# A change to a kernel

A Trainium2 kernel in raw Bass. Each change is traced through the code before it is run; then its result is given, and at the end why.

## The inputs

From the reference program:

~~~python
D_MODEL = 1024
BATCH = 1
SEQ = 512
DEPTH = 1
DEC_BATCH = 8
DEC_SEQ = 4
PAST_LEN = 4096
PAGE_SIZE = 128
ML_HEADS = 4
ML_DK = 128
ML_DV = 128
GLA_HEADS = 4
GLA_DK = 64
GLA_DV = 128
GLA_RANK = 16
GLA_TAU = 16.0
MIX_WIDTH = ML_HEADS * ML_DV + GLA_HEADS * GLA_DV
CHUNK = 64
N_MEM = 256
XA_HEADS = 4
XA_DH = D_MODEL // XA_HEADS
D_FF = 2816
EPS = 1e-6
IN_SIZES = (ML_HEADS * ML_DK, ML_HEADS * ML_DK, ML_HEADS * ML_DV, ML_HEADS, ML_HEADS, ML_HEADS * ML_DV,
            GLA_HEADS * GLA_DK, GLA_HEADS * GLA_DK, GLA_HEADS * GLA_DV, GLA_RANK, GLA_HEADS * GLA_DV)
D_IN = sum(IN_SIZES)
kernel_name = 'hymba_mlstm_gla_macaron_memxattn_step'
~~~

The reference program's inputs, by name, type and shape:

~~~text
x_prompt: float32 [1, 512, 1024]
x_sample: float32 [8, 4, 1024]
mem_prompt: float32 [1, 256, 1024]
cache_mem_k: float32 [1, 8, 256, 4, 256]
cache_mem_v: float32 [1, 8, 256, 4, 256]
state_mlstm_c: float32 [1, 8, 4, 128, 128]
state_mlstm_n: float32 [1, 8, 4, 128]
state_mlstm_m: float32 [1, 8, 4]
state_gla_s: float32 [1, 8, 4, 64, 128]
ffn1_norm_g: float32 [1, 1024]
ffn1_w_gate: float32 [1, 1024, 2816]
ffn1_w_up: float32 [1, 1024, 2816]
ffn1_w_down: float32 [1, 2816, 1024]
mix_norm_g: float32 [1, 1024]
w_in: float32 [1, 1024, 3608]
mlstm_b_i: float32 [1, 4]
mlstm_b_f: float32 [1, 4]
mlstm_out_g: float32 [1, 512]
gla_w_a2: float32 [1, 16, 256]
gla_b_a: float32 [1, 256]
gla_out_g: float32 [1, 512]
w_out: float32 [1, 1024, 1024]
xattn_norm_g: float32 [1, 1024]
mem_norm_g: float32 [1, 1024]
xattn_w_q: float32 [1, 1024, 1024]
xattn_w_k: float32 [1, 1024, 1024]
xattn_w_v: float32 [1, 1024, 1024]
xattn_w_o: float32 [1, 1024, 1024]
ffn2_norm_g: float32 [1, 1024]
ffn2_w_gate: float32 [1, 1024, 2816]
ffn2_w_up: float32 [1, 1024, 2816]
ffn2_w_down: float32 [1, 2816, 1024]
final_norm_g: float32 [1024]
~~~

## The kernel

This version passes the check below. Parts that the changes do not touch are left out, as marked.

~~~python
import concourse.bass as bass
from concourse import mybir
from contextlib import ExitStack
D = 1024
ND = D // 128
TP, B, TS = 512, 8, 4
NS = B * TS
T = TP + NS
HT = T // 2
FF = 2816
NF = FF // 128
H, DK, DV, GK = 4, 128, 128, 64
L = 128
NC = TP // L
# ... lines 15 to 19 left out
Z_GA, Z_GATE, Z_GQ, Z_GK, Z_GV, Z_MQ, Z_MK, Z_MV, Z_MO, Z_GG, NZ = 0, 1, 2, 4, 6, 10, 14, 18, 22, 26, 30
COL_MQ, COL_MI, COL_MF, COL_MO, COL_GQ, COL_GA, COL_GG = 0, 1536, 1540, 1544, 2056, 3080, 3096
C_ID, C_ONE, C_LEVEL, C_CAUSAL = 0, 128, 256, 256 + (LEVELS + 1) * 64
C_RESTART = C_CAUSAL + 128
# ... lines 24 to 27 left out
LOG_EXP = "natural_log_exp_and_others"
# ... lines 29 to 31 left out
def build(nc, a, o):
    ctx = ExitStack()
    with ctx:
        sems = {}
        def sem(name):
            if name not in sems:
                sems[name] = ctx.enter_context(nc.semaphore(name))
            return sems[name]
# ... lines 40 to 46 left out
        def at(name, shape, offset, dt=F32):
# ... lines 48 to 50 left out
            assert offset + size <= END, name
# ... lines 52 to 61 left out
        assert p <= AT_W
# ... lines 63 to 90 left out
        gate_b, p = at("gate_b", [64, 1], p)
        m0, p = at("m0", [H, B], p)
        scan_in, p = at("scan_in", [H, 3, B, TS + 1], p)
# ... lines 94 to 105 left out
        xp_nat, p = at("xp_nat", [128, NC, D], p)
        xs_nat, p = at("xs_nat", [NS, D], p)
        gain_rows, p = at("gain_rows", [N_GAIN, 128], p)
        x_junk, p = at("x_junk", [128, D], p)
        assert p <= AT_W
# ... lines 111 to 116 stand in the diff
        lv_qk = []
        p = AT_H + NZ * T * 4
        for n in range(2):
            t_, p = at(f"lv_qk{n}", [128, 4, TP], p)
            lv_qk.append(t_)
        assert p <= AT_H + NZ * T * 4 + 8 * T * 4
        lv_e, p = at("lv_e", [128, 2, T], AT_SQ)
        lv_acc, p = at("lv_acc", [128, NC, H, 64], p)
        assert p <= AT_SQ + 6 * T * 4
# ... lines 126 to 131 left out
        ew, p = at("ew", [128, H, L], p)
# ... lines 133 to 144 left out
        assert p <= AT_H
        v_s, kw_s, gk_s, gv_s = v1_tok[:, 0, :], kw_tok[:, 0, :], gk_tok[:, 0, :], gv_tok[:, 0, :]
        ew_s, p_s, p_heads = ew[:, 0, 0:NS], ew[:, 1, 0:NS], pw[:, 0, :]
        ys = ew[:, 2:4, :].rearrange("p a (h t) -> p (a h) t", h=H)
# ... lines 149 to 153 left out
        assert p <= AT_SQ + 2 * T * 4
        y_tok, p = at("ym_tok", [128, 2 * H, L], AT_SQ + 3 * T * 4)
        assert p <= AT_SQ + 5 * T * 4
        p = AT_H + NZ * T * 4 + 8 * T * 4 + 2 * T * 4
# ... lines 158 to 161 left out
        gla_ring, p = at("gla_ring", [128, 2, B, DV], AT_H + (NZ + R_B) * T * 4)
        s_nrow, p = at("s_nrow", [NS, DK], p)
        assert p <= AT_H + (NZ + 10) * T * 4
        q_row, p = at("q_row", [128, H, T // 2], AT_H)
        assert p <= AT_H + Z_GQ * T * 4
        y_hi, _ = at("y_hi", [128, 2 * H, T], AT_H + Z_MK * T * 4, F32R)
        y_lo, _ = at("y_lo", [128, 2 * H, T], AT_H + Z_GV * T * 4, F32R)
        assert Z_MQ == Z_GV + H and Z_MV == Z_MK + H
        mem_hi, p = at("mem_hi", [128, ND, MEM], AT_H + Z_MO * T * 4, F32R)
        mem_lo, p = at("mem_lo", [128, ND, MEM], p, F32R)
        assert p <= AT_H + NZ * T * 4
        mem_nat, p = at("mem_nat", [128, 2, D], AT_H + Z_GQ * T * 4)
        assert p <= AT_H + Z_GV * T * 4
        mem_sq, p = at("mem_sq", [128, D], AT_H)
        assert p <= AT_H + Z_GQ * T * 4
# ... lines 177 to 182 left out
        assert p <= AT_H + Z_MK * T * 4 and after_xq + 4 * D * 4 <= AT_H + NZ * T * 4
        kT = []
        p = AT_H + NZ * T * 4
# ... lines 186 to 190 left out
        kv += [at("kv4", [128, 2, D], AT_H + NZ * T * 4)[0], at("kv5", [128, 2, D], AT_H + Z_MK * T * 4)[0],
# ... lines 192 to 195 left out
        assert p <= AT_W
        yf, p = at("yf", [128, ND, T], AT_H)
        yf_tok, p = at("yf_tok", [128, NC + 1, D], p)
        assert p <= AT_W
        ps = ctx.enter_context(nc.psum_tensor("ps", [128, 8, 512], F32))
        gg_sig = [sq[0], sig[0], sq[1], sig[1]]
        S_DECAY = 7
        S_DIFF = [9 + 2 * n for n in range(LEVELS + 1)]
        S_QK = [k + 1 for k in S_DIFF]
# ... lines 205 to 210 stand in the diff
        restart = const[:, C_RESTART:C_RESTART + T]
        s_causal = own_causal[:, 0:NS]
        own = own_causal[:, NS:NS + B]
        s_level = own_causal[:, NS + B:].rearrange("p (n t) -> p n t", n=3)
        def level_mask(n):
# ... lines 216 to 225 left out
        def by_head(bank, n=L):
# ... lines 227 to 235 left out
        U_IN, B_IN = U_DN1 + 3 * ND, B_N2 + 1
        assert B_IN % 4 == 2
        U_OUT, B_OUT = U_IN + NZ, B_IN + NZ
# ... lines 239 to 245 left out
        U_KV, B_KV = U_OUT + ND, (B_N3 + 1, B_N3 + 2, B_N3 + 5, B_N3 + 6)
# ... lines 247 to 262 left out
        DN_K = [(0, 8), (8, 15), (15, 22)]
# ... lines 264 to 267 left out
        def _(sp):
# ... lines 269 to 287 left out
            def load_down(n, u0):
                with sp.Fori(0, 2) as i:
                    for k in range(12):
                        lo, hi = DN_K[k % 3]
# ... lines 292 to 300 left out
            sp.wait_ge(lo_done, U_IN + 1 - 3)
# ... lines 302 to 304 left out
            sp.dma_start(gate_unit[:, :, 32:32 + H], w_in[:, :, COL_MF:COL_MF + H])\
              .then_inc(raw_ready[(U_IN + 1) % 4], 16)
# ... lines 307 to 318 left out
        def _(pool):
            steps = [0]
            def link(ins):
                steps[0] += 1
                ins.then_inc(sem("pool_chain"), 1)
                pool.wait_ge(sem("pool_chain"), steps[0])
# ... lines 325 to 328 left out
            pool.dma_start(gate_b[0:H, :], a["mlstm_b_i"].rearrange("a h -> h a")).then_inc(sem("small_in"), 16)
            pool.dma_start(gate_b[32:32 + H, :], a["mlstm_b_f"].rearrange("a h -> h a")).then_inc(sem("small_in"), 16)
            pool.dma_start(m0[:, :], a["state_mlstm_m"][0].rearrange("b h -> h b"),
                           allow_slow_non_contiguous=True).then_inc(sem("small_in"), 16)
            pool.wait_ge(sem("evac"), B_IN)
# ... lines 334 to 341 left out
            pool.wait_ge(sem("pe_unit"), U_IN + NZ)
# ... lines 343 to 345 left out
            pool.wait_ge(sem("levels_done"), 1)
# ... lines 347 to 376 left out
                pool.wait_ge(sem("evac"), B_UPD[n] + 1)
# ... lines 378 to 393 left out
            pool.wait_ge(sem("pe_unit"), U_OUT + ND)
            load_cache(a["cache_mem_k"], 0, K_BUF[0])
            pool.wait_ge(sem("evac"), B_KV[1] + 1)
            pool.dma_start(mem_k_out, mem_k_nat[:, :, :]).then_inc(sem("k_stored"), 16)
            pool.wait_ge(sem("pe_unit"), U_KV + 16)
            for b in (1, 2):
                load_cache(a["cache_mem_k"], b, K_BUF[b])
            pool.wait_ge(sem("evac"), B_KV[3] + 1)
# ... lines 402 to 427 left out
        def _(act):
            raw_ready = [sem(f"raw_ready{n}") for n in range(4)]
            pe_unit, evac = sem("pe_unit"), sem("evac")
            steps = [0]
            def link(ins):
                steps[0] += 1
                ins.then_inc(sem("act_chain"), 1)
                act.wait_ge(sem("act_chain"), steps[0])
            def split(u0, i=0, per=0):
                act.wait_ge(raw_ready[u0 % 4], 16 * (u0 // 4 + 1) + i * (4 * per))
                if u0 >= 2:
                    act.wait_ge(pe_unit, i * per + (u0 - 1))
                act.activation(w_hi[u0 % 2][:, :], raw[u0 % 4][:, :], ACT.Copy).then_inc(sem("hi_done"), 1)
# ... lines 441 to 445 left out
            def norm_inverse(g, buf):
                act.preload_act_table_set(LOG_EXP)
                act.wait_ge(sem("norm_mm"), g + 1)
                act.activation(halves(sig[0][:, :]), pair(buf), ACT.Ln, bias=EPS, scale=1.0 / D).then_inc(evac, 1)
                act.wait_ge(evac, buf + 1)
                act.activation(rinv[:, :], sig[0][:, :], ACT.Exp, scale=-0.5).then_inc(sem("norm_inv"), 1)
# ... lines 452 to 489 left out
            def ffn_up(n, u0, b0):
                act.preload_act_table(ACT.Sigmoid)
                with act.Fori(0, NF // 2) as i:
                    for k in range(4):
                        j = k // 2
                        if k % 2 == 0:
                            split(u0 + k + 2, i, 4)
                            act.wait_ge(evac, i * 4 + (b0 + k + 1))
                            act.activation(sig[j][:, :], sq[j][:, :], ACT.Sigmoid).then_inc(sem("sig_done"), 1)
                        else:
                            split(u0 + k + 2, i, 4)
# ... lines 501 to 507 left out
            def ffn_down(u0, b0, r0, gain):
                for k in range(24):
                    if k == 23 and gain is not None:
                        split(u0 + k + 2)
                    if k % 3 == 2:
                        block_done(k // 3, b0, r0, gain)
                    if k < (23 if gain is not None else 22):
                        split(u0 + k + 2)
            def residual(u0, bufs, r0, gain, beside):
                for k in range(ND):
                    if k == ND - 1:
                        split(u0 + k + 2)
                    block_done(k, bufs[k] - k, r0, gain)
                    if k < ND - 1:
                        split(u0 + k + 2)
                    beside(k)
            def beside_w_out(k):
# ... lines 525 to 529 left out
                if k == 2:
                    link(act.activation(mem_r[:, 1, :], mem_r[:, 0, :], ACT.Ln, bias=EPS, scale=1.0 / D))
                    link(act.activation(mem_r[:, 0, :], mem_r[:, 1, :], ACT.Exp, scale=-0.5))
                if k in (3, 5):
# ... lines 534 to 536 left out
                    for d in range(4):
                        act.activation(mem_hi[:, 4 * n + d, :], ps[:, q + d // 2, MEM * (d % 2):MEM * (d % 2) + MEM],
                                       ACT.Copy, scale=gains[:, G_MEM + 4 * n + d:G_MEM + 4 * n + d + 1])\
                           .then_inc(sem("mem_hi_done"), 1)
            def kv_evac(n):
# ... lines 542 to 544 left out
                act.activation(dst[:, 0, cols], ps[:, q, :], ACT.Copy, scale=mem_r[:, 0, 0:1])
                act.activation(dst[:, 1, cols], ps[:, q + 1, :], ACT.Copy, scale=mem_r[:, 0, 1:2]).then_inc(evac, 1)
# ... lines 547 to 553 left out
            norm_inverse(1, B_N2)
            def level_exp(n):
                act.wait_ge(sem("lv_diff"), n)
                link(act.activation(lv_e[:, :, :], lv_e[:, :, :], ACT.Abs))
                act.activation(lv_e[:, :, :], lv_e[:, :, :], ACT.Exp, scale=-1.0 / TAU).then_inc(sem("lv_exp"), 1)
# ... lines 559 to 564 stand in the diff
                if k == S_DECAY:
                    act.wait_ge(sem("y_decay"), 1)
                    link(act.activation(lv_e[:, :, :], decay[:, :, :], ACT.Abs))
                    link(act.activation(lv_e[:, :, :], lv_e[:, :, :], ACT.Exp, scale=-1.0))
                    act.activation(lv_e[:, :, :], lv_e[:, :, :], ACT.Ln, bias=1.0).then_inc(sem("log_decay"), 1)
                if k in S_DIFF:
                    level_exp(S_DIFF.index(k) + 1)
                if k == S_SUM:
                    act.wait_ge(sem("lv_qk"), LEVELS + 1)
                    act.activation(lv_e[:, :, :], decay[:, :, :], ACT.Exp, scale=1.0 / TAU).then_inc(sem("in_exp"), 1)
# ... lines 575 to 603 stand in the diff
                    act.wait_ge(sem("cols_made"), 1)
                for h in range(H):
                    ins = act.activation(kw_tok[:, h, :], ps[:, 4, h * DK:(h + 1) * DK], ACT.Copy,
                                         scale=cols[:, c, 1, h:h + 1])
                ins.then_inc(sem("kw_done"), 1)
# ... lines 609 to 625 left out
            def chunk_scales(c):
                act.wait_ge(sem("ssr_done"), c + 1)
                link(act.activation(rstd[:, :], ss8[:, :], ACT.Ln, bias=EPS, scale=1.0 / DV))
                act.activation(rstd[:, :], rstd[:, :], ACT.Exp, scale=-0.5).then_inc(sem("rstd_done"), 1)
                act.wait_ge(sem("rstd_done"), c + 1)
                for h in range(H):
                    ins = act.activation(y_tok[:, H + h, :], ps[:, 2, h * DV:(h + 1) * DV], ACT.Copy,
                                         scale=rstd[:, H + h:H + h + 1])
# ... lines 634 to 637 left out
            def sample_copies():
# ... lines 639 to 641 left out
                for r in range(2):
                    ins = act.activation(gk_s[:, 64 * r:64 * r + 64], ps[:, 6, 256 + 64 * r:320 + 64 * r], ACT.Copy,
                                         scale=of_half[:, r:r + 1])
                ins.then_inc(sem("gk_done"), 1)
                act.wait_ge(sem("w_arg"), NC + 1)
# ... lines 647 to 653 stand in the diff
                chunk_squares(c)
                chunk_scales(c)
                if c + 1 < NC:
                    weights_exp(c + 1)
                    key_tokens(c + 1)
# ... lines 659 to 667 left out
            link(act.activation(rstd[:, 0:2], ss8[:, 0:2], ACT.Ln, bias=EPS, scale=1.0 / DV))
            act.activation(rstd[:, 0:2], rstd[:, 0:2], ACT.Exp, scale=-0.5).then_inc(sem("rstd_done"), 1)
            act.wait_ge(sem("rstd_done"), NC + 1)
            act.activation(y_tok[:, 1, :], ps[:, 4, 0:DV], ACT.Copy, scale=rstd[:, 1:2]).then_inc(sem("y_gla"), 1)
            act.wait_ge(sem("y_gated"), 2 * NC + 1)
            act.activation(y_hi[:, :, TP:T], ys, ACT.Copy).then_inc(sem("ym_hi"), 1)
            residual(U_OUT, OUT_BUF, 8, None, beside_w_out)
            for u in range(16):
                if u == 2:
                    norm_inverse(2, B_N3)
                if u < 13:
                    split(U_KV + u + 2)
# ... lines 680 to 683 left out
                if u >= 13:
                    split(U_KV + u + 2)
# ... lines 686 to 692 left out
            with act.Fori(0, 2) as i:
                for k in range(4):
                    split(U_XQ + k + 2, i, 4)
            def exp_rows(n_mx, heads, scores, dst):
                for h in range(heads):
                    ins = act.activation(dst(h), scores(h), ACT.Exp, bias=xmx[:, h:h + 1], scale=1.0 / 16,
# ... lines 699 to 754 left out
        def _(dve):
            pe_unit, evac = sem("pe_unit"), sem("evac")
            steps = [0]
            def link(ins):
                steps[0] += 1
                ins.then_inc(sem("dve_chain"), 1)
                dve.wait_ge(sem("dve_chain"), steps[0])
            def split(u0, i=0, per=0):
                dve.wait_ge(sem("hi_done"), i * per + (u0 + 1))
                dve.tensor_tensor(w_lo[u0 % 2][:, :], raw[u0 % 4][:, :], w_hi[u0 % 2][:, :].bitcast(F32),
                                  ALU.subtract).then_inc(sem("lo_done"), 1)
            def add_square(r):
# ... lines 767 to 770 left out
                else:
                    dve.wait_ge(sem("acc_done"), r)
                    dve.tensor_tensor(acc[:, :], acc[:, :], sq[r % 2][:, :], ALU.add).then_inc(sem("acc_done"), 1)
            def norm_lo(g, gain, d):
                hi, lo = (xn2_hi, xn2_lo) if gain == G_FFN2 else (xn_hi, xn_lo)
# ... lines 776 to 801 left out
            def ffn_up(n, u0, b0):
                p0 = NF * n
                with dve.Fori(0, NF // 2) as i:
                    for k in range(4):
# ... lines 806 to 811 left out
                        else:
# ... lines 813 to 825 left out
                            dve.tensor_tensor((h_lo, h2_lo)[n][:, fb, :].rearrange("p a t -> p (a t)"), hf[j][:, :],
                                              (h_hi, h2_hi)[n][:, fb, :].bitcast(F32).rearrange("p a t -> p (a t)"),
                                              ALU.subtract).then_inc(sem("hl_done"), 1)
            def add_block(d, buf, scale):
                dve.scalar_tensor_tensor(out=halves(x[:, d, :].rearrange("p a t -> p (a t)")), in0=pair(buf),
                                         scalar=scale, in1=halves(x[:, d, :].rearrange("p a t -> p (a t)")),
                                         op0=ALU.mult, op1=ALU.add).then_inc(evac, 1)
# ... lines 833 to 871 left out
            def row(r, lo=0, hi=T):
                return rows[:, r, lo:hi]
            def by_chunk(r):
                return rows[:, r, 0:TP].rearrange("p (c t) -> p c t", c=NC)
            def by_seq(r):
                return rows[:, r, TP:T].rearrange("p (b t) -> p b t", b=B)
            def make_decay():
                dve.wait_ge(sem("log_decay"), 1)
                link(dve.scalar_tensor_tensor(out=lv_e[:, :, :], in0=decay[:, :, :], scalar=0.0, in1=lv_e[:, :, :],
                                              op0=ALU.min, op1=ALU.subtract))
                for n in range(2):
                    ins = dve.tensor_tensor_scan(decay[:, n, :], restart, lv_e[:, n, :], 0.0, ALU.mult, ALU.add)
                link(ins)
            def level_diff(n):
# ... lines 886 to 888 left out
                if half <= 16:
                    dst = lv_e[:, :, :].rearrange("p f t -> p (f t)").rearrange("p (b t) -> p b t", t=2 * half)
                    src = decay[:, :, :].rearrange("p f t -> p (f t)").rearrange("p (b t) -> p b t", t=2 * half)
                    dve.tensor_tensor(dst, src, src[:, :, half - 1:half].broadcast_to(list(src.shape)),
                                      ALU.subtract).then_inc(sem("lv_diff"), 1)
                else:
                    dst = lv_e[:, :, 0:TP].rearrange("p f (b t) -> p f b t", t=2 * half)
                    src = decay[:, :, 0:TP].rearrange("p f (b t) -> p f b t", t=2 * half)
                    dve.tensor_tensor(dst, src, src[:, :, :, half - 1:half].broadcast_to(list(src.shape)),
                                      ALU.subtract).then_inc(sem("lv_diff"), 1)
            def level_qk(n):
# ... lines 900 to 902 left out
                if n <= 2:
                    dve.tensor_tensor(s_lv[:, n - 1, 0, :, :], z[:, Z_GQ:Z_GQ + 2, TP:T], lv_e[:, :, TP:T], ALU.mult)
                    dve.tensor_tensor(s_lv[:, n - 1, 1, :, :], z[:, Z_GK:Z_GK + 2, TP:T], lv_e[:, :, TP:T], ALU.mult)
                dve.tensor_tensor(lv_qk[n % 2][:, :, :].rearrange("p (a f) t -> p a f t", a=2),
                                  z[:, Z_GQ:Z_GQ + 4, 0:TP].rearrange("p (a f) t -> p a f t", a=2),
                                  lv_e[:, :, 0:TP].unsqueeze(1).broadcast_to([128, 2, 2, TP]), ALU.mult)\
                   .then_inc(sem("lv_qk"), 1)
            def level_masked(m):
# ... lines 911 to 917 left out
                dve.copy_predicated(lv_acc[:, :, :, :].rearrange("p c (k r) t -> p r (c k) t", r=2),
                                    mask.broadcast_to([128, 2, 2 * NC, 64]),
                                    ps[:, bank:bank + 2, :].rearrange("p r (q t) -> p r q t", t=64))\
                   .then_inc(sem("lv_masked"), 1)
            def level_sum():
                dve.wait_ge(sem("lv_masked"), LEVELS + 1)
                dve.wait_ge(sem("zeros_set"), 1)
                for lo in (0, 64):
                    dve.tensor_scalar(gla_a[lo:lo + 64, :, :, lo:lo + 64], lv_acc[lo:lo + 64, :, :, :],
# ... lines 927 to 936 left out
                link(dve.tensor_tensor(s_a, s_ta[:, 0, :], s_ta[:, 1, :], ALU.add))
                link(dve.tensor_tensor(s_a, s_a, s_ta[:, 2, :], ALU.add))
                link(dve.tensor_tensor(ga_heads.rearrange("p (h t) -> p h t", h=H), s_a.unsqueeze(1).broadcast_to([128, H, NS]),
                                       of_head[:, :].unsqueeze(2).broadcast_to([128, H, NS]), ALU.mult))
            e_last = hf[0][:, 0:2 * (NC + B)].rearrange("p (f n) -> p f n", f=2)
            def into_chunk():
# ... lines 943 to 945 left out
                dve.tensor_copy(e_last[:, :, 0:NC], lv_e[:, :, L - 1:TP:L])
                link(dve.tensor_copy(e_last[:, :, NC:NC + B], lv_e[:, :, TP + TS - 1:T:TS]))
                for n in range(2):
                    src = decay[:, n, 0:TP].rearrange("p (c t) -> p c t", c=NC)
                    dve.tensor_tensor(lv_e[:, n, 0:TP].rearrange("p (c t) -> p c t", c=NC),
                                      src[:, :, L - 1:L].broadcast_to([128, NC, L]), src, ALU.subtract)
                    src = decay[:, n, TP:T].rearrange("p (b t) -> p b t", b=B)
                    ins = dve.tensor_tensor(lv_e[:, n, TP:T].rearrange("p (b t) -> p b t", b=B),
                                            src[:, :, TS - 1:TS].broadcast_to([128, B, TS]), src, ALU.subtract)
                ins.then_inc(sem("in_diff"), 1)
            def out_of_chunk():
# ... lines 957 to 982 stand in the diff
                                  ALU.add)
                dve.tensor_tensor(by_seq(R_WL), by_seq(R_U), by_seq(R_W)[:, :, TS - 1:TS].broadcast_to([H, B, TS]),
                                  ALU.add).then_inc(sem("rows_made"), 1)
            def gla_gate(j):
                dve.wait_ge(sem("gg_sig"), j + 1)
                dve.scalar_tensor_tensor(out=z[:, Z_GG + j, :], in0=z[:, Z_GG + j, :],
                                         scalar=gains[:, G_GLA + j:G_GLA + j + 1], in1=gg_sig[j][:, :],
                                         op0=ALU.mult, op1=ALU.mult).then_inc(sem("gates_made"), 1)
            for k in range(NZ):
# ... lines 992 to 998 stand in the diff
                    dve.tensor_copy(own_causal[:, :], ps[:, 4, 320:320 + B + 4 * NS])
                    for n in range(2):
                        ins = dve.tensor_scalar(halves(decay[:, n, :]), ps[:, 4 + 2 * n:6 + 2 * n, 0:HT],
                                                gains[:, G_BA + n:G_BA + n + 1], None, ALU.add)
                    ins.then_inc(sem("y_decay"), 1)
                    link(dve.tensor_reduce(of_head[:, :], ident.rearrange("p (h t) -> p h t", h=H), AX.X, ALU.add))
                    dve.tensor_tensor(of_half[:, :], of_head[:, 0:2], of_head[:, 2:4], ALU.add)
                    link(dve.tensor_tensor(own_head[:, :].rearrange("p (h b) -> p h b", h=H),
                                           of_head[:, :].unsqueeze(2).broadcast_to([128, H, B]),
                                           own.unsqueeze(1).broadcast_to([128, H, B]), ALU.mult))
                if k == S_DECAY + 1:
                    make_decay()
                if k in S_DIFF:
                    level_diff(S_DIFF.index(k) + 1)
                if k in S_QK:
                    level_masked(S_QK.index(k))
# ... lines 1015 to 1031 stand in the diff
                                      [:, :, 1, :], DK ** -0.5, None, ALU.mult)
                    dve.tensor_copy(cols[:, :, 2, :], ps[:, 6, 0:12 * NC].rearrange("p (c r h) -> p c r h", c=NC, r=3)[:, :, 2, :])
                    dve.tensor_copy(il[:, :, :], ps[:, 6, 64:64 + H * NC].rearrange("p (h c) -> p h c", h=H))\
                       .then_inc(sem("cols_made"), 1)
                    for mask in (causal, s_causal):
                        link(dve.tensor_scalar(mask, mask, -1.0, 1.0e30, ALU.add, ALU.mult))
                    dve.wait_ge(sem("mo_sig"), 1)
                    for j in range(H):
                        dve.tensor_scalar(z[:, Z_MO + j, :], z[:, Z_MO + j, :], gains[:, G_ML + j:G_ML + j + 1], None,
# ... lines 1041 to 1043 left out
            def chunk_weights(c):
# ... lines 1045 to 1047 left out
                for h in range(H):
                    ins = dve.scalar_tensor_tensor(out=ew[:, h, :], in0=ps[:, 6, h * L:(h + 1) * L],
                                                   scalar=cols[:, c, 0, h:h + 1], in1=causal, op0=ALU.add, op1=ALU.min)
                ins.then_inc(sem("w_arg"), 1)
# ... lines 1052 to 1055 left out
            def chunk_products(c):
                dve.wait_ge(sem("w_exp"), c + 1)
                dve.wait_ge(sem("qk_mm"), c + 1)
                dve.scalar_tensor_tensor(out=pw[:, :, :], in0=by_head(3), scalar=DK ** -0.5, in1=ew[:, :, :],
# ... lines 1060 to 1074 left out
            def state_mlstm(c):
                dve.wait_ge(sem("cn_mm"), c + 1)
                if c:
                    dve.wait_ge(sem("cn_done"), c)
                    for h in range(H):
                        ins = dve.scalar_tensor_tensor(out=cn_st[:, h, :], in0=cn_st[:, h, :], scalar=il[:, h, c:c + 1],
                                                       in1=sums(3)[:, h // 2, h % 2, :], op0=ALU.mult, op1=ALU.add)
# ... lines 1082 to 1084 left out
            def state_gla(c):
# ... lines 1086 to 1088 left out
                for h in range(H):
                    r = 64 * (h % 2)
                    new = ps[r:r + 64, 5, h * DV:(h + 1) * DV]
                    if c:
                        ins = dve.scalar_tensor_tensor(out=s_st[r:r + 64, h, :], in0=s_st[r:r + 64, h, :],
                                                       scalar=e_last[r:r + 64, h // 2, c:c + 1], in1=new,
                                                       op0=ALU.mult, op1=ALU.add)
# ... lines 1096 to 1105 left out
            def chunk_gates(c):
# ... lines 1107 to 1111 left out
                for n, zb in enumerate((Z_MO, Z_GG)):
                    dve.tensor_tensor(y_raw[:, H * n:H * n + H, :], by_head(n), z[:, zb:zb + H, c * L:(c + 1) * L],
                                      ALU.mult).then_inc(sem("y_gated"), 1)
            def chunk_lo(c):
                dve.wait_ge(sem("ym_hi"), c + 1)
                dve.tensor_tensor(y_lo[:, :, c * L:(c + 1) * L], y_raw[:, :, :],
                                  y_hi[:, :, c * L:(c + 1) * L].bitcast(F32), ALU.subtract).then_inc(sem("ym_lo"), 1)
            il_s = rinv[:, 0:H * B].rearrange("p (h b) -> p h b", h=H)
            def sample_rows():
                dve.wait_ge(sem("zeros_set"), 6)
                for pr in range(2):
                    for r in range(2):
                        ins = dve.tensor_copy(s_row[pr][64 * r:64 * r + 64, :].rearrange("p (b x) -> p b x", b=B)
                                              [:, :, NS * r:NS * r + TS],
                                              z[64 * r:64 * r + 64, Z_GQ + pr, TP:T].rearrange("p (b t) -> p b t", b=B))
                ins.then_inc(sem("rows_filled"), 1)
            def sample_stats():
# ... lines 1129 to 1133 left out
                dve.scalar_tensor_tensor(out=ew_s, in0=ps[:, 7, 0:NS], scalar=scol[:, 0:1], in1=s_causal, op0=ALU.add,
                                         op1=ALU.min).then_inc(sem("w_arg"), 1)
                dve.tensor_tensor(q_in_s, ps[:, 7, 128:128 + H * NS].rearrange("p (h t) -> p h t", h=H),
                                  z[:, Z_MQ:Z_MQ + H, TP:T], ALU.mult).then_inc(sem("q_in_done"), 1)
# ... lines 1138 to 1145 left out
                dve.tensor_tensor(s_qn.rearrange("p h (b t) -> p h b t", b=B),
                                  q_in_s.rearrange("p h (b t) -> p h b t", b=B),
                                  s_n[:, :, :].rearrange("p b h -> p h b").unsqueeze(3).broadcast_to([128, H, B, TS]),
                                  ALU.mult).then_inc(sem("qn_done"), 1)
            def sample_products():
                dve.wait_ge(sem("w_exp"), NC + 1)
                link(dve.scalar_tensor_tensor(out=p_s, in0=ps[:, 7, 64:64 + NS], scalar=DK ** -0.5, in1=ew_s,
                                              op0=ALU.mult, op1=ALU.mult))
                dve.tensor_tensor(p_heads.rearrange("p (h t) -> p h t", h=H), p_s.unsqueeze(1).broadcast_to([128, H, NS]),
                                  of_head[:, :].unsqueeze(2).broadcast_to([128, H, NS]), ALU.mult).then_inc(sem("p_done"), 1)
            def own_values(n):
                src = (v_s[:, 0:DV], gv_s)[n]
                dve.tensor_tensor(v_own[n][:, :, :], src.unsqueeze(1).broadcast_to([128, B, DV]),
# ... lines 1159 to 1164 stand in the diff
            for c in range(NC):
                chunk_dens(c)
                state_mlstm(c)
                dve.wait_ge(sem("ss_done"), c + 1)
                dve.tensor_tensor(ss8[:, 0:H], ss8[:, 0:H], rden2[:, :], ALU.mult).then_inc(sem("ssr_done"), 1)
# ... lines 1170 to 1201 left out
            dve.tensor_tensor(s_n2[:, :, :].rearrange("p b h -> p h b"),
                              ps[:, 6, 0:H * B].rearrange("p (h b) -> p h b", h=H),
                              s_n2[:, :, :].rearrange("p b h -> p h b"), ALU.add).then_inc(sem("n_new"), 1)
            dve.wait_ge(sem("back_mm"), NC + 1)
            dve.tensor_tensor(ys, ps[:, 7, 0:2 * H * NS].rearrange("p (h t) -> p h t", t=NS), z[:, Z_MO:Z_MO + 2 * H, TP:T],
                              ALU.mult).then_inc(sem("y_gated"), 1)
            dve.wait_ge(sem("ym_hi"), NC + 1)
            dve.tensor_tensor(y_lo[:, :, TP:T], ys, y_hi[:, :, TP:T].bitcast(F32), ALU.subtract)\
# ... lines 1210 to 1214 left out
            def state_update(n):
# ... lines 1216 to 1222 left out
                scaled = dve.tensor_tensor(st, st, keep.unsqueeze(3).broadcast_to([128, 2, 4, DV]), ALU.mult)
# ... lines 1224 to 1231 left out
                dve.tensor_tensor(st, ps[:, q:q + 2, :], st, ALU.add).then_inc(evac, 1)
# ... lines 1233 to 1236 left out
            residual(U_OUT, OUT_BUF, 8, 2, None, beside_updates)
            for u in range(16):
                if u < 13:
                    split(U_KV + u + 2)
# ... lines 1241 to 1346 left out
        def _(pe):
            pe_unit, evac, lo_done = sem("pe_unit"), sem("evac"), sem("lo_done")
# ... lines 1349 to 1404 left out
            def step(u, b, hi, lo, i=0):
                pe.wait_ge(lo_done, i * 4 + (u + 1))
                pe.wait_ge(evac, i * 4 + (b - 3))
                unit(u, b, hi, lo, 0, 8, True, True)
            def blocks(u0, b0, bodies, hi, lo, made=None, base_=0, g=None):
                if made is not None:
                    first_two(u0, b0, hi, lo, made, base_, g)
                    for k in (2, 3):
                        step(u0 + k, b0 + k, hi, lo)
                    bodies, u0, b0 = bodies - 1, u0 + 4, b0 + 4
                with pe.Fori(0, bodies) as i:
                    for k in range(4):
                        step(u0 + k, b0 + k, hi, lo, i)
            def ffn_down(n, u0, b0):
                with pe.Fori(0, 2) as i:
                    for k in range(12):
# ... lines 1421 to 1423 left out
                        lo, hi = DN_K[k % 3]
                        if k < 3:
                            pe.wait_ge(sem("hl_done"), NF * n + hi)
                        unit(u0 + k, b0 + k // 3, (h_hi, h2_hi)[n], (h_lo, h2_lo)[n], lo, hi - lo, k % 3 == 0, k % 3 == 2)
            blocks(U_UP1, B_UP1, NF // 2, xn_hi, xn_lo, XN_MADE, 0, 0)
            ffn_down(0, U_DN1, B_DN1)
            first_two(U_IN, B_IN, xn_hi, xn_lo, XN_MADE, 8, 1)
            def decay_product():
                pe.wait_ge(evac, B_IN + Z_GV)
# ... lines 1433 to 1444 left out
            def level_scores(n):
                if n == 0:
                    q_, k_ = z[:, Z_GQ:Z_GQ + 2, :], z[:, Z_GK:Z_GK + 2, :]
                    pe.wait_ge(evac, B_IN + Z_GV)
# ... lines 1449 to 1468 left out
                if n == LEVELS + 1:
                    pe.wait_ge(sem("lv_masked"), n)
                    for m in range(3):
                        for h in range(H):
                            rr, pr = slice(64 * (h % 2), 64 * (h % 2) + 64), h // 2
                            k_ = s_lv[rr, m - 1, 1, pr, :] if m else z[rr, Z_GK + pr, TP:T]
                            q_ = s_lv[rr, m - 1, 0, pr, :] if m else z[rr, Z_GQ + pr, TP:T]
                            ins = mm(ps[NS * h:NS * h + NS, 4, NS * m:NS * m + NS], k_, q_)
                ins.then_inc(sem("lv_mm"), 1)
            for k in range(2, NZ):
                pe.wait_ge(lo_done, U_IN + k + 1)
                pe.wait_ge(evac, B_IN + k - (3 if k < Z_GV else 1))
                unit(U_IN + k, B_IN + k if k < Z_GV else k % 2, xn_hi, xn_lo, 0, 8, True, True)
                if k == S_DECAY - 1:
# ... lines 1483 to 1489 stand in the diff
                        for m, r in enumerate((R_U, R_WL, R_EM)):
                            at_ = 12 * c + 4 * m
                            pe.transpose(ps[:, 6, at_:at_ + H], rows[:, r, c * L:(c + 1) * L], const[0:H, 0:H])
                    for h in range(H):
                        ins = mm(ps[:, 6, 64 + NC * h:64 + NC * (h + 1)], sel[:, h, :], rows[:, R_WI, L - 1:TP:L])
                    ins.then_inc(sem("cols_mm"), 1)
            def spread(bank, r, tt, n):
                for h in range(H):
                    ins = mm(ps[:, bank, h * n:h * n + n], sel[:, h, :], rows[:, r, tt])
# ... lines 1499 to 1503 left out
            def weights(c):
# ... lines 1505 to 1507 left out
                spread(6, R_W, tt, L).then_inc(sem("w_mm"), 1)
                if c:
                    pe.wait_ge(sem("gv_done"), c)
                    spread(7, R_WI, tt, L).then_inc(sem("wi_mm"), 1)
# ... lines 1512 to 1517 left out
                ins.then_inc(sem("qk_mm"), 1)
                to_tokens(4, Z_MK, 4, tt, L).then_inc(sem("k_mm"), 1)
            def values(c):
# ... lines 1521 to 1524 left out
                pe.wait_ge(sem("w_arg"), c + 1)
# ... lines 1526 to 1566 left out
            def sample_tokens():
                tt = slice(TP, T)
# ... lines 1569 to 1575 left out
                for h in range(H):
                    mm(ps[NS * h:NS * h + NS, 7, 0:NS], sel[:, h, 0:NS], rows[:, R_W, tt])
                for m, r in enumerate((R_U, R_WL, R_EM)):
                    for h in range(H):
                        mm(ps[NS * h:NS * h + NS, 7, NS + m:NS + m + 1], rows[:, r, tt], const[0:H, h:h + 1])
                for h in range(H):
                    mm(ps[NS * h:NS * h + NS, 7, 64:64 + NS], z[:, Z_MK + h, tt], z[:, Z_MQ + h, tt])
                for h in range(H):
                    mm(ps[:, 7, 128 + NS * h:128 + NS * h + NS], sel[:, h, :], rows[:, R_WI, tt])
# ... lines 1585 to 1614 left out
            def sample_update(n):
# ... lines 1616 to 1619 left out
                pe.wait_ge(evac, buf - 3)
                for e in range(2):
                    if n < 4:
                        rr, keys, vo = slice(NS * (2 * (n // 2) + e), NS * (2 * (n // 2) + e + 1)), kw_s, v_own[0]
                    else:
# ... lines 1625 to 1636 stand in the diff
                if c + 1 < NC:
                    weights(c + 1)
                    scores_and_keys(c + 1)
                else:
                    sample_tokens()
# ... lines 1642 to 1645 left out
            def out_half(k, half):
                pe.wait_ge(lo_done, U_OUT + k + 1)
                pe.wait_ge(sem("ym_lo"), NC - 1 if half == 0 else NC + 1)
                unit(U_OUT + k, B_OUT + k, y_hi, y_lo, 0, 8, True, True, half_=half)
# ... lines 1650 to 1663 left out
            for k in range(2, ND):
                step(U_OUT + k, OUT_BUF[k], y_hi, y_lo)
# ... lines 1666 to 1873 left out
~~~

## The check

Each version is built for the chip and then run in the instruction-level simulator with its race detector on. The run must end, and the outputs must be finite and agree with the reference within bounds. A version can fail by a data race, a semaphore race, a deadlock, NaN or inf, wrong values, a read of memory that it has not written, or a refusal by the build. The simulator fills memory that was never written with NaN and refuses most reads of bytes that still belong to an earlier tile.

## Change 1, to the kernel above

~~~diff
--- before.py
+++ after.py
@@ -111,6 +111,7 @@
         z, p = at("z", [128, NZ, T], AT_H)
         rows, p = at("rows", [H, 8, T], p)
         R_U, R_W, R_M, R_WI, R_EM, R_WL, R_B, R_T = range(8)
+        E_U, E_B, E_M, E_W, E_T = Z_GG + 1, Z_GG + 2, Z_GG + 3, Z_MO, Z_MO + 1
         decay, p = at("decay", [128, 2, T], p)
         gla_a, p = at("gla_a", [128, NC, H, L], p)
         assert p <= AT_W
@@ -205,6 +206,8 @@
         S_SCORES = [9] + [k + 2 for k in S_DIFF]
         S_SUM = S_SCORES[-1] + 1
         S_IN, S_OUT, S_ROWS = S_SUM + 1, S_SUM + 2, S_SUM + 3
+        S_LOG = 10
+        assert S_LOG + 3 < Z_MO
         ident = const[:, C_ID:C_ID + 128]
         ones = const[:, C_ONE:C_ONE + 128]
         causal = const[:, C_CAUSAL:C_CAUSAL + 128]
@@ -559,6 +562,9 @@
             def gg_sigmoid(j):
                 act.wait_ge(evac, B_IN + Z_GG + j + 1)
                 act.activation(gg_sig[j][:, :], z[:, Z_GG + j, :], ACT.Sigmoid).then_inc(sem("gg_sig"), 1)
+            def weights_exp(c):
+                act.wait_ge(sem("w_arg"), c + 1)
+                act.activation(ew[:, :, :], ew[:, :, :], ACT.Exp).then_inc(sem("w_exp"), 1)
             assert S_ROWS + 1 < NZ
             for k in range(NZ):
                 split(U_IN + k + 2)
@@ -575,29 +581,28 @@
                 if k == S_IN:
                     act.wait_ge(sem("in_diff"), 1)
                     act.activation(lv_e[:, :, :], lv_e[:, :, :], ACT.Exp, scale=1.0 / TAU).then_inc(sem("in_exp"), 1)
-                if k == S_IN:
+                if k == S_LOG:
                     act.wait_ge(sem("y_rows"), 1)
-                    link(act.activation(rows[:, R_T, :], rows[:, R_W, :], ACT.Abs))
-                    link(act.activation(rows[:, R_T, :], rows[:, R_T, :], ACT.Exp, scale=-1.0))
-                    act.activation(rows[:, R_T, :], rows[:, R_T, :], ACT.Ln, bias=1.0).then_inc(sem("log_rows"), 1)
-                if k == S_ROWS:
+                    link(act.activation(z[0:H, E_T, :], z[0:H, E_W, :], ACT.Abs))
+                    link(act.activation(z[0:H, E_T, :], z[0:H, E_T, :], ACT.Exp, scale=-1.0))
+                    act.activation(z[0:H, E_T, :], z[0:H, E_T, :], ACT.Ln, bias=1.0).then_inc(sem("log_rows"), 1)
+                if k == S_OUT:
                     act.wait_ge(sem("rows_made"), 1)
                     for dst, src, scale in ((R_WI, R_WI, 1.0), (R_EM, R_M, -1.0), (R_WL, R_WL, 1.0)):
                         act.activation(rows[:, dst, :], rows[:, src, :], ACT.Exp, scale=scale)\
                            .then_inc(sem("rows_exp"), 1)
+                    act.wait_ge(sem("levels_done"), 1)
                     act.preload_act_table(ACT.Sigmoid)
-                if k == S_ROWS + 1:
-                    act.wait_ge(sem("levels_done"), 1)
+                if k == S_ROWS:
                     act.wait_ge(evac, B_IN + Z_MO + 4)
                     act.activation(z[:, Z_MO:Z_MO + 4, :], z[:, Z_MO:Z_MO + 4, :], ACT.Sigmoid).then_inc(sem("mo_sig"), 1)
-                for j in range(4):
-                    if k == max(Z_GG + j + 1, S_ROWS + 1):
+                for j in range(3):
+                    if k == max(Z_GG + j + 1, S_ROWS):
                         gg_sigmoid(j)
-            gg_sigmoid(3)
-            act.preload_act_table_set(LOG_EXP)
-            def weights_exp(c):
-                act.wait_ge(sem("w_arg"), c + 1)
-                act.activation(ew[:, :, :], ew[:, :, :], ACT.Exp).then_inc(sem("w_exp"), 1)
+                if k + 2 == NZ:
+                    gg_sigmoid(3)
+                    act.preload_act_table_set(LOG_EXP)
+                    weights_exp(0)
             def key_tokens(c):
                 act.wait_ge(sem("k_mm"), c + 1)
                 if c == 0:
@@ -647,7 +652,6 @@
                 act.activation(ew_s, ew_s, ACT.Exp).then_inc(sem("w_exp"), 1)
                 act.wait_ge(sem("cols_made"), 2)
                 act.activation(kw_s, ps[:, 6, 0:DK], ACT.Copy, scale=scol[:, 3:4]).then_inc(sem("kw_done"), 1)
-            weights_exp(0)
             key_tokens(0)
             value_tokens(0)
             for c in range(NC):
@@ -957,26 +961,32 @@
                 dve.wait_ge(sem("in_exp"), 2)
                 dve.tensor_tensor(z[:, Z_GK:Z_GK + 2, :], z[:, Z_GK:Z_GK + 2, :], lv_e[:, :, :], ALU.mult)\
                    .then_inc(sem("levels_done"), 1)
+            def early(r, lo=0, hi=T):
+                return z[0:H, r, lo:hi]
+            def early_seq(r):
+                return z[0:H, r, TP:T].rearrange("p (b t) -> p b t", b=B)
             def make_rows():
                 dve.wait_ge(sem("log_rows"), 1)
-                link(dve.scalar_tensor_tensor(out=row(R_W), in0=row(R_W), scalar=0.0, in1=row(R_T), op0=ALU.min,
+                link(dve.scalar_tensor_tensor(out=early(E_W), in0=early(E_W), scalar=0.0, in1=early(E_T), op0=ALU.min,
                                               op1=ALU.subtract))
-                dve.tensor_tensor_scan(row(R_B), restart[0:H, :], row(R_W), 0.0, ALU.mult, ALU.add)
-                dve.tensor_tensor_scan(row(R_M, 0, TP), row(R_W, 0, TP), row(R_U, 0, TP), 0.0, ALU.add, ALU.max)
+                dve.tensor_tensor_scan(early(E_B), restart[0:H, :], early(E_W), 0.0, ALU.mult, ALU.add)
+                dve.tensor_tensor_scan(early(E_M, 0, TP), early(E_W, 0, TP), early(E_U, 0, TP), 0.0, ALU.add, ALU.max)
                 dve.memset(scan_in[:, 0, :, 0:1], -3.0e38)
                 dve.tensor_copy(scan_in[:, 1, :, 0:1], m0[:, :].unsqueeze(2))
-                dve.tensor_copy(scan_in[:, 0, :, 1:], by_seq(R_W))
-                dve.memset(row(R_WI, 0, L), 0.0)
-                link(dve.tensor_copy(scan_in[:, 1, :, 1:], by_seq(R_U)))
+                dve.tensor_copy(scan_in[:, 0, :, 1:], early_seq(E_W))
+                link(dve.tensor_copy(scan_in[:, 1, :, 1:], early_seq(E_U)))
                 link(dve.tensor_tensor_scan(scan_in[:, 2, :, :].rearrange("p b t -> p (b t)"),
                                             scan_in[:, 0, :, :].rearrange("p b t -> p (b t)"),
                                             scan_in[:, 1, :, :].rearrange("p b t -> p (b t)"), 0.0, ALU.add, ALU.max))
-                link(dve.tensor_copy(by_seq(R_M), scan_in[:, 2, :, 1:]))
+                link(dve.tensor_copy(early_seq(E_M), scan_in[:, 2, :, 1:]))
             def make_weight_rows():
-                dve.tensor_tensor(row(R_U), row(R_U), row(R_B), ALU.subtract)
-                dve.tensor_tensor(row(R_W), row(R_B), row(R_M), ALU.subtract)
+                dve.tensor_copy(row(R_M), early(E_M))
+                dve.tensor_tensor(row(R_U), early(E_U), early(E_B), ALU.subtract)
+                dve.tensor_tensor(row(R_W), early(E_B), early(E_M), ALU.subtract)
+                dve.memset(row(R_WI, 0, L), 0.0)
                 dve.tensor_copy(by_chunk(R_WI)[:, 1:NC, :],
-                                by_chunk(R_M)[:, 0:NC - 1, L - 1:L].broadcast_to([H, NC - 1, L]))
+                                early(E_M, 0, TP).rearrange("p (c t) -> p c t", c=NC)[:, 0:NC - 1, L - 1:L]
+                                .broadcast_to([H, NC - 1, L]))
                 link(dve.tensor_copy(by_seq(R_WI), m0[:, :].unsqueeze(2).broadcast_to([H, B, TS])))
                 dve.tensor_tensor(row(R_WI), row(R_WI), row(R_W), ALU.add)
                 dve.tensor_tensor(by_chunk(R_WL), by_chunk(R_U), by_chunk(R_W)[:, :, L - 1:L].broadcast_to([H, NC, L]),
@@ -992,7 +1002,8 @@
                 dve.wait_ge(pe_unit, U_IN + k + 1)
                 dve.tensor_tensor(halves(z[:, k, :]), pair(B_IN + k if k < Z_GV else k % 2), halves(rinv[:, :]),
                                   ALU.mult).then_inc(evac, 1)
-                split(U_IN + k + 2)
+                if k + 1 < NZ:
+                    split(U_IN + k + 2)
                 if k == S_DECAY:
                     dve.wait_ge(sem("small_in"), 16 * 6)
                     dve.wait_ge(sem("a2_mm"), 1)
@@ -1015,17 +1026,18 @@
                     level_qk(S_QK.index(k) + 1)
                 if k == S_SUM:
                     level_sum()
+                if k == S_LOG:
+                    dve.tensor_scalar(early(E_U), z[0:H, Z_GATE, :], gate_b[0:H, 0:1], None, ALU.add)
+                    dve.tensor_scalar(early(E_W), z[32:32 + H, Z_GATE, :], gate_b[32:32 + H, 0:1], None, ALU.add)\
+                       .then_inc(sem("y_rows"), 1)
+                if k == S_LOG + 2:
+                    make_rows()
                 if k == S_IN:
                     into_chunk()
-                    dve.tensor_scalar(row(R_U), z[0:H, Z_GATE, :], gate_b[0:H, 0:1], None, ALU.add)
-                    dve.tensor_scalar(row(R_W), z[32:32 + H, Z_GATE, :], gate_b[32:32 + H, 0:1], None, ALU.add)\
-                       .then_inc(sem("y_rows"), 1)
                 if k == S_OUT:
                     out_of_chunk()
-                    make_rows()
-                if k == S_ROWS:
                     make_weight_rows()
-                if k == S_ROWS + 2:
+                if k == S_ROWS + 1:
                     dve.wait_ge(sem("cols_mm"), 1)
                     dve.tensor_copy(cols[:, :, 0, :], ps[:, 6, 0:12 * NC].rearrange("p (c r h) -> p c r h", c=NC, r=3)[:, :, 0, :])
                     dve.tensor_scalar(cols[:, :, 1, :], ps[:, 6, 0:12 * NC].rearrange("p (c r h) -> p c r h", c=NC, r=3)
@@ -1159,6 +1171,7 @@
                                   own.unsqueeze(2).broadcast_to([128, B, DV]), ALU.mult).then_inc(sem("v_own"), 1)
             dve.memset(v1_tok[:, :, DV:DV + 1], 1.0).then_inc(sem("tok_set"), 1)
             chunk_weights(0)
+            split(U_OUT + 1)
             chunk_products(0)
             gla_gate(2)
             gla_gate(3)
@@ -1483,7 +1496,7 @@
                     decay_product()
                 if k in S_SCORES:
                     level_scores(S_SCORES.index(k))
-                if k == S_ROWS + 1:
+                if k == S_ROWS:
                     pe.wait_ge(sem("rows_exp"), 3)
                     pe.wait_ge(sem("levels_done"), 1)
                     for c in range(NC):
@@ -1625,12 +1638,12 @@
                         rr, keys, vo = slice(64 * e, 64 * e + 64), gk_s, v_own[1]
                     ins = mm(ps[:, 2 * (buf % 4) + e, :], keys[rr, :], vo[rr, j:j + 4, :].rearrange("p b v -> p (b v)"))
                 ins.then_inc(sem("upd_mm"), 1)
-            pe.wait_ge(evac, B_IN + NZ)
             pe.wait_ge(sem("cols_made"), 1)
             weights(0)
             scores_and_keys(0)
             pe.wait_ge(sem("tok_set"), 1)
             values(0)
+            pe.wait_ge(evac, B_IN + NZ)
             for c in range(NC):
                 outputs(c)
                 states(c)
~~~

### Trace

1. The hunks, in order.
 - Names `E_U, E_B, E_M, E_W, E_T` = z slots 27, 28, 29, 22, 23.
 - `S_LOG = 10`, with an assert against `Z_MO`.
 - ACT: `weights_exp` is defined earlier.
 - ACT loop: the log chain moves from `S_IN` to `S_LOG` on z slots. The rows' Exp moves to `S_OUT`, the mo Sigmoid to `S_ROWS`. `gg_sigmoid` runs for j 0..2 by k. `gg_sigmoid(3)`, the LOG_EXP preload and `weights_exp(0)` go to `k + 2 == NZ`.
 - ACT: the later `weights_exp(0)` is removed.
 - DVE: `make_rows` and `make_weight_rows` use the early slots. The R_WI memset moves, and R_M gets a copy.
 - DVE: the last split leaves the loop. The gate-row steps move to k = 10 and 12, weight rows to `S_OUT`, cols to `S_ROWS + 1`. `split(U_OUT + 1)` follows `chunk_weights(0)`.
 - PE: cols transposes move to `S_ROWS`. The `evac` wait moves after `values(0)`.

2. Step numbers. The last level has half 64 in a chunk of 128, so index LEVELS+1 is 7 and LEVELS = 6. Then `S_DIFF` = 9..21, `S_QK` = 10..22, `S_SCORES` = 9, 11, ..., 23, `S_SUM` = 24, `S_IN` = 25, `S_OUT` = 26, `S_ROWS` = 27. The asserts hold: 28 < 30, and `S_LOG + 3` = 13 < 22.

3. Are the borrowed z slots free? E_W (22) and E_T (23) are last read by `make_rows` at k = 12; z[22] is evacuated at k = 22. E_U, E_B, E_M (27, 28, 29) are last read by `make_weight_rows` at k = 26, and `z[:, 27]` is written at k = 27 by the same DVE queue, after the links in `make_weight_rows`. The units read `xn_hi, xn_lo`, not z. This closes by those indices.

4. Who writes the bytes first? At k = 10 DVE writes E_U and E_W from `z[0:H, Z_GATE, :]` and `z[32:32 + H, Z_GATE, :]`; Z_GATE = 1 was evacuated at k = 1, with links in between in `make_decay` (k = 8). `gate_b` and `m0` are covered by `small_in` 96 at k = 7. Each tensor_scalar has one tensor input with its pointer scalar at the same start partition (0 or 32), so the operands are legal. ACT waits `y_rows` 1, links Abs and Exp, and Ln increments `log_rows`. DVE waits `log_rows` 1 at k = 12 before overwriting E_W. E_B and the first part of E_M are written by scans before later links. Abs, Exp and Ln fit the active LOG_EXP set.

5. Does `rows` overlap a live tile? `lv_qk0` starts at the same bytes, AT_H + NZ*T*4. The first `rows` write is now at k = 26. The last level scores are issued at PE k = 23; `level_sum` at k = 24 must use level 7, though its waiting lines are partly left out. The old first write was at k = 25, so the new one is later, and the early work at k = 10 and 12 avoids these bytes. In `make_weight_rows` the memset and both R_WI copies precede the link on the last copy, then the add reads R_WI. R_M is copied before `rows_made`, which ACT awaits.

6. Does ACT k = 26 deadlock? It waits `rows_made` and `levels_done`. DVE k = 26 needs `in_exp` 2, given by ACT at k = 25, and hi_done for weight U_IN+28, given by ACT's split at the top of k = 26. PE's unit 26 needs no later ACT work. PE k = 27 issues unit 27 first, then waits `rows_exp` 3, already on its way. DVE k = 28 needs `cols_mm` (PE k = 27) and `mo_sig` (ACT k = 27, needing `evac` B_IN+26). No cycle.

7. Does ACT k = 28 deadlock? After `split(U_IN + 30)` it reaches `gg_sigmoid(3)`, which waits `evac` B_IN+30. That needs DVE k = 29. Weight 29 was split at k = 27, and weight 30 on DVE k = 28 needs only ACT's split already done. DVE k = 29 has no split, because of `if k + 1 < NZ`. Unit 29 on PE waits `evac` B_IN+28. `weights_exp(0)` then waits `w_arg` 1, from `chunk_weights(0)` after the DVE loop; PE's `weights(0)` waits only `cols_made` in print, and the displaced evac wait is later. DVE's `split(U_OUT + 1)` needs ACT `split(U_IN + 31)` at k = 29, reached after `weights_exp(0)`, whose argument is already given. It closes without a cycle.

8. In what order do the four gg sigmoids run? The condition is `k == max(Z_GG + j + 1, S_ROWS)`:
 - j = 0: max(27, 27), k = 27.
 - j = 1: max(28, 27), k = 28.
 - j = 2: max(29, 27), k = 29.
 - j = 3: `k + 2 == NZ`, k = 28, after j = 1.
 So ACT's order is 0, 1, 3, 2. `gg_sig` reaches 3 when sigmoid 3 finishes, and 4 when sigmoid 2 finishes. In the kernel before, j = 3 came after the loop, so the order was 0, 1, 2, 3.

9. Who relies on the order? `gla_gate(j)` does `dve.wait_ge(sem("gg_sig"), j + 1)`. `gla_gate(2)` waits 3, which sigmoid 3 supplies. It then reads `gg_sig[2]` = `sq[1]` and rewrites `z[:, 28, :]` in place. Sigmoid 2 on ACT writes `sq[1]` and reads `z[:, 28, :]`. Is anything else ordering them?
 - DVE waits hi_done from `split(U_IN + 31)`. That ACT instruction stands before sigmoid 2, so it covers nothing after it.
 - `chunk_products(0)` waits `w_exp` 1, from `weights_exp(0)` at ACT k = 28, also before sigmoid 2.
 - It waits `qk_mm` 1, from PE's `scores_and_keys(0)`; the printed end shows qk_mm before the key tokens that ACT consumes later. Lines 1060 to 1074 and 1512 to 1517 are left out, but no printed wait there follows ACT's third-in-index sigmoid.
 - `gla_gate(3)` waits 4, but comes after `gla_gate(2)`.
 Engines run independently apart from semaphores, as the Trainium skill says in its architecture overview. So the write of `sq[1]` and its read, and the read of `z[:, 28, :]` and its overwrite, are unordered.

10. Would timing hide it? ACT may finish sigmoid 2 while DVE does `split(U_OUT + 1)` and the products, so the values could come out right; the race detector asks for an order, not luck. The increment order of the four sigmoids on ACT is fixed, so the semaphore itself is not ambiguous: the wrong instruction is simply the third. Sigmoid 2 also runs after the LOG_EXP preload. The Trainium skill's ScalarE page says a compiler pass puts a load before every activation that needs one, so this costs a table switch rather than decides the verdict.

11. Remaining places. PE's `values(0)` waits `w_arg` 1, which DVE issues after its k = 29 evacuation, so moving the `B_IN + NZ` wait is covered. Cols transposes at `S_ROWS` write bank 6 while the units from k ≥ Z_GV use pairs 0 and 1, banks 0 to 3; `levels_done` guards the earlier use. Deferred lo split: `out_half` waits `lo_done`, in count order. These close.

12. Weighing. The row relocation and the queue order hold. The fault is the swap of sigmoids 2 and 3, certain from the indices on every schedule: `gla_gate(2)` is released without sigmoid 2. The forecast is a data race between ACT's Sigmoid on z slot 28 into `sq[1]` and DVE's `gla_gate(2)`.

Verdict before the run: it fails with a data race (chance of passing: 7 in 100).

### Result

The version failed with a data race.

~~~text
PsumBankConflict: PSUM bank conflict (core 0): DVE READ(ps) and the earlier PE WRITE(ps) both use PSUM bank 3, partitions 0-31, and nothing orders them: the earlier instruction is PE instruction #4949 and engine DVE is only synchronized with PE instructions through #4941.
Prior Instruction I-6096 :  PE Matmult out=[dt.float32@ps_set+1920:[[4096, 128], [1, 128]]] in=[dt.float32@z_96_set+7072:[[16320, 128], [1, 128]], dt.float32@z_96_set+9248:[[16320, 128], [1, 128]]] start_tensor_calc=True stop_tensor_calc=True tile_size=(128, 128) tile_position=(0, 0)  update:S[qk_mm]++1
Current Instruction I-2368 : DVE TensorTensor wait:S[pe_unit]>=98 out=[dt.float32@z_96_set+15776:[[16320, 128], [1, 544]]] in=[dt.float32@ps_set+1024:[[4096, 128], [512, 2], [1, 272]], dt.float32@rinv_69_set:[[544, 128], [1, 544]]] op=AluOpType.mult  update:S[evac]++1
~~~

## Trying a fix

PE instruction #4949, the `qk_mm` matmul of `scores_and_keys(0)`, writes bank 3 at ps+1920. DVE's last evacuation waits `pe_unit` 98, so k = 29, and reads `pair(1)`, banks 2 and 3. The change moved `pe.wait_ge(evac, B_IN + NZ)` behind `values(0)`. What remains, `cols_made` 1, is raised at DVE k = `S_ROWS + 1` = 28, before that read, so unit 29's result can be overwritten. The wait must precede `scores_and_keys(0)`; behind `weights(0)`, which uses bank 6, it leaves that early work free. Steps 8 and 9 also found a fault not yet shown: `gg_sigmoid(3)` at k = 28 precedes `gg_sigmoid(2)` at 29. Capping j = 2 at `NZ - 2` restores the count's meaning without delaying `weights_exp(0)`.

~~~diff
--- before.py
+++ after.py
@@ -598,5 +598,5 @@
                     act.activation(z[:, Z_MO:Z_MO + 4, :], z[:, Z_MO:Z_MO + 4, :], ACT.Sigmoid).then_inc(sem("mo_sig"), 1)
                 for j in range(3):
-                    if k == max(Z_GG + j + 1, S_ROWS):
+                    if k == min(max(Z_GG + j + 1, S_ROWS), NZ - 2):
                         gg_sigmoid(j)
                 if k + 2 == NZ:
@@ -1641,8 +1641,8 @@
             pe.wait_ge(sem("cols_made"), 1)
             weights(0)
+            pe.wait_ge(evac, B_IN + NZ)
             scores_and_keys(0)
             pe.wait_ge(sem("tok_set"), 1)
             values(0)
-            pe.wait_ge(evac, B_IN + NZ)
             for c in range(NC):
                 outputs(c)
~~~

The restored wait orders bank 3's matmuls after DVE's k = 29 read. From PE that read needs only `pe_unit` 98, already issued, so no cycle follows. At ACT k = 28 the sigmoids run 1, 2, 3; sigmoid 2 needs `evac` B_IN + 29, raised at the head of DVE k = 28, before DVE waits for anything later. All counts stay unchanged. The risk is a further overlap in left-out lines, such as a tile over `sq[1]`, which seems smaller than the two closed faults. Chance of passing: 82 in 100.

The patched version passed the check.

The run confirms that the patched version passes the simulator's check; it was not run on a chip. The restored wait cures the bank 3 fault. It holds `scores_and_keys(0)` and what follows it until the k = 29 evacuation is done, while `weights(0)` stays early. The cap on the sigmoid step was not tested alone, so neither its need nor the race it addresses is proven. The words "without delaying `weights_exp(0)`" are not right: sigmoid 2 now stands before `weights_exp(0)` on the ACT queue, though its wait asks for no more than the wait of `gg_sigmoid(3)` already does.

## Why change 1 failed

The deciding rule: a PE write and a DVE read of one PSUM bank and quadrant need an order. The Trainium skill's PSUM page says that their overlap raises `PSUM_COLLISION`; the scores could also replace unit 29's result before it is read. Before the change two waits gave the order: `evac` for `B_IN + NZ`, and `cols_made`, then raised at `S_ROWS + 2` = 29. A chip is exposed to harm (not run).

The trace in hindsight. The outcome was reached by a wrong cause: steps 8, 9 and 12 decided on `gla_gate(2)`, while the message names the bank 3 pair.

Step 11 is false: "so moving the `B_IN + NZ` wait is covered". `scores_and_keys(0)` is issued before `values(0)`, so its bank 3 writes precede both the `w_arg` wait and the moved `evac` wait. Step 12's "the queue order hold" falls with it.

The order 0, 1, 3, 2 in step 8 recounts correctly. The race of step 9 likely exists, but no run shows it, and the step rests partly on left-out lines. The patched version lacks it, since it issues sigmoid 2 before sigmoid 3. Its pass does not settle that doubt.

To carry over. When a change moves a wait later on one engine's queue, or moves the signal that gates that queue earlier, list every instruction that the moved wait or signal no longer holds back, and check the bytes and the PSUM banks that it reads or writes against accesses still pending on another engine.
